# A change to a kernel

A Trainium2 kernel in raw Bass. Each change is traced through the code before it is run; then its result is given, and at the end why.

## The inputs

From the reference program:

~~~python
D_MODEL = 1024
BATCH = 1
SEQ = 512
DEPTH = 2
DN_HEADS = 4
DN_DK = 128
DN_DV = 128
DN_CONV = 4
DN_CHUNK = 64
DN_WIDTH = DN_HEADS * DN_DV
POOL_WINDOWS = (2, 4, 8, 16)
POOL_GROUP = 128
POOL_WIDTH = POOL_GROUP * len(POOL_WINDOWS)
SA_HEADS = 4
SA_HEAD_DIM = 128
SA_WIDTH = SA_HEADS * SA_HEAD_DIM
IDX_HEADS = 4
IDX_DIM = 64
TOPK_MAX = 256
Q_BLOCK = 128
ROPE_THETA = 10000.0
NORM_EPS = 1e-6
N_BRANCH = 3
BRANCH_WIDTH = 512
SPLIT_SIZES = (DN_WIDTH, DN_WIDTH, DN_WIDTH, DN_WIDTH, DN_HEADS, DN_HEADS,
               POOL_WIDTH, POOL_WIDTH,
               SA_WIDTH, SA_WIDTH, SA_WIDTH, SA_WIDTH, IDX_HEADS * IDX_DIM, IDX_DIM, IDX_HEADS,
               N_BRANCH * D_MODEL)
IN_WIDTH = sum(SPLIT_SIZES)
DEPTH_2 = 1
N_HEADS = 8
N_KV = 2
HEAD_DIM = 64
HPG = N_HEADS // N_KV
NSA_WIDTH = N_HEADS * HEAD_DIM
KV_WIDTH = N_KV * HEAD_DIM
ROPE_DIM = HEAD_DIM // 4
ROPE_THETA_2 = 500000.0
CMP_BLOCK = 32
CMP_STRIDE = 16
SLC_BLOCK = 64
N_SLC = 16
WINDOW = 512
def setup_inputs(seed=0):
    out = dict(first_inputs(seed))
    for name, value in second_inputs(seed + 1).items():
        if name != "x":
            out[name + "_2"] = value
    return out
def setup_inputs(seed=0):
    import zlib
    import numpy as np
    out = dict(_drawn_inputs(seed))
    spreads = {}
    factors = {'gate_b': 8.0,
     'dn_onorm': 5.524,
     'q_norm': 8.0,
     'k_norm': 8.0,
     'norm1_w_2': 8.0,
     'q_norm_w_2': 8.0,
     'k_norm_w_2': 21.816,
     'phi_k_pos_2': 64.0,
     'phi_v_pos_2': 194.68,
     'conv_b_2': 11.097,
     'lru_ba_2': 64.0,
     'lru_bx_2': 47.536,
     'norm2_w_2': 19.763}
    for name, (base, spread) in spreads.items():
        noise = np.random.default_rng([zlib.crc32(name.encode()), seed]).standard_normal(out[name].shape)
        drawn = base * np.exp(spread * noise) if base else spread * noise
        out[name] = jnp.asarray(drawn.astype(out[name].dtype))
    for name, factor in factors.items():
        out[name] = (out[name] * factor).astype(out[name].dtype)
    return out
~~~

## The kernel

This version passes the check below. Parts that the changes do not touch are left out, as marked.

~~~python
import math
from contextlib import ExitStack
import numpy as np
import concourse.bass as bass
from concourse import mybir
F32 = mybir.dt.float32
F32R = mybir.dt.float32r
ACT = mybir.ActivationFunctionType
ALU = mybir.AluOpType
AXX = mybir.AxisListType.X
T = 512
D = 1024
# ... lines 13 to 72 left out
    for n, key in enumerate(keys):
# ... lines 74 to 115 left out
        self.at, self.parts, self.n = {}, [], 0
    def add(self, name, a):
        a = np.asarray(a, np.float32)
        a = a.reshape(128, -1)
        self.at[name] = (self.n, self.n + a.shape[1])
        self.parts.append(a)
        self.n += a.shape[1]
    def array(self):
        return np.ascontiguousarray(np.concatenate(self.parts, axis=1))
def rope_np(seq, dim, theta):
    inv = theta ** (-np.arange(0, dim, 2, dtype=np.float32) / np.float32(dim))
    ang = np.arange(seq, dtype=np.float32)[:, None] * inv[None, :].astype(np.float32)
    return np.cos(ang).astype(np.float32), np.sin(ang).astype(np.float32)
def constants():
# ... lines 130 to 139 stand in the diff
    c.add("reset", reset)
    cnt = np.zeros((4, 16), np.float32)
    for g, w in enumerate((2, 4, 8, 16)):
        cnt[g] = np.float32(1.0) / np.minimum(np.arange(1, 17), w).astype(np.float32)
    c.add("count", np.broadcast_to(cnt[None], (128, 4, 16)))
    c.add("eps", np.full((128, 1), EPS))
# ... lines 146 to 175 left out
    at, n = {}, 0
# ... lines 177 to 184 left out
        at[name] = (n, n + k)
        n += k
    return at, n
def pack_columns(I):
    at, n = column_names()
# ... lines 190 to 210 left out
    swapped = np.concatenate([np.arange(8, 16), np.arange(8), np.arange(16, 64)])
# ... lines 212 to 217 left out
    put("lam", chunks(I["lru_lambda_2"][0]))
# ... lines 219 to 222 left out
    def then_inc(self, sem, n=1):
        return self
NOTHING = Nothing()
SHARED = {
    "pe_heads": "dn_mm tp gl h_g h_kk dn_up on_up h_w h_kv h_r h_uw sc_w sc_s sc_o on_mm",
    "pe_rows": "norm_mm qk_mean q2_mm k2_mm pl_mm lru_mm",
    "pe_attend": "sel_mm sp_s sp_t sp_o ns_s ns_t ns_o cm_s cm_t",
    "pe_compress": "ph_mm c_tr c_out ck_mm",
# ... lines 231 to 243 stand in the diff
    "dve_sums": "acc acc2 f_sq",
# ... lines 245 to 248 left out
        self.nc, self.stack, self.counting = nc, stack, True
# ... lines 250 to 262 left out
    def sig(self, name, *key, by=1):
        s = self.sem(name)
        if not name.startswith("free"):
            of = SEM_OF.get(name, name)
            self.n[of] = self.n.get(of, 0) + by
            if self.counting:
                assert (name, key) not in self.value, (name, key)
                self.value[(name, key)] = self.n[of]
        if self.counting:
            assert (name, key) not in self.used, (name, key)
            self.used.add((name, key))
        assert (name, key) in self.value, (name, key)
        return s, by
    def dma(self, name, *key):
        return self.sig(name, *key, by=16)
    def at(self, name, *key):
        return (None, 0) if self.counting else (self.sem(name), self.value[(name, key)])
# ... lines 280 to 287 left out
    def wait_ge(self, sem, value):
        if self.e is not None and self.passed.get(sem.name, 0) < value:
            self.passed[sem.name] = value
            self.e.wait_ge(sem, value)
    def dma(self, out, in_):
        return NOTHING if self.e is None else self.e.dma_start(out, in_)
class Vec(Lane):
    def tt(self, out, a, b, op):
        return NOTHING if self.e is None else self.e.tensor_tensor(out, a, b, op)
    def ts(self, out, a, s1, op0, s2=None, op1=None):
        if self.e is None:
            return NOTHING
        if s2 is None:
            return self.e.tensor_scalar(out, a, s1, None, op0)
        return self.e.tensor_scalar(out, a, s1, s2, op0, op1)
    def stt(self, out, a, s, b, op0, op1):
        return NOTHING if self.e is None else self.e.scalar_tensor_tensor(out=out, in0=a, scalar=s, in1=b, op0=op0, op1=op1)
    def cp(self, out, a):
        return NOTHING if self.e is None else self.e.tensor_copy(out, a)
# ... lines 307 to 320 left out
class Act(Lane):
    both = False
    def act(self, out, a, func, scale=1.0, bias=None, acc=None):
        if self.e is None:
            return NOTHING
        if func == ACT.Ln and not self.both:
            self.e.preload_act_table_set("natural_log_exp_and_others")
        if func in (ACT.Ln, ACT.Tanh):
            self.both = func == ACT.Ln
        kw = {}
        if bias is not None:
            kw["bias"] = bias
        if acc is not None:
            kw["accum_out"] = acc
        return self.e.activation(out, a, func, scale=scale, **kw)
    def cp(self, out, a):
        return NOTHING if self.e is None else self.e.activation(out, a, ACT.Copy)
    def tables(self):
        self.both = True
# ... lines 340 to 342 left out
    def mm(self, out, lhsT, rhs, start, stop, share=False):
        return NOTHING if self.e is None else self.e.matmul(out, lhsT, rhs, start=start, stop=stop, skip_group_check=share)
# ... lines 345 to 366 left out
def lagged(jobs):
    live = []
    def advance():
        live[:] = [g for g in live if next(g, "end") != "end"]
    for product, follow in jobs:
        next(product)
        advance()
        yield
        next(product, None)
        advance()
        if next(follow, "end") != "end":
            live.append(follow)
        yield
    while live:
        advance()
        yield
def idle(n):
    for _ in range(n):
        yield
def both(a, b):
    while True:
        x, y = next(a, "end"), next(b, "end")
        if x == "end" and y == "end":
            return
        yield
RSTD = (ACT.Ln, ACT.Exp)
def build(nc, units, consts, tabA, tabB, cols, poolw, lruw, phi1, phi2, x_in, x_out, cpack, apack, bpack):
    keys = plan()
    place = {key: n for n, key in enumerate(keys)}
    n_units = len(keys)
    n_cst = cpack.at["causal"][0]
    names, _ = column_names()
    ctx = ExitStack()
    bk = Counts(nc, ctx)
    sig, dma, at, nth = bk.sig, bk.dma, bk.at, bk.nth
    def done(*key):
        return at("unit", place[key])
    def sb(name, shape, dt=F32, stack=ctx):
# ... lines 405 to 414 stand in the diff
    wh = [sb(f"wh{i}", [128, U], F32R) for i in range(NS)]
    wl = [sb(f"wl{i}", [128, U], F32R) for i in range(NS)]
    nacc, nr = sb("nacc", [128, T]), sb("nr", [128, T])
    sCs = ExitStack()
    sCr = sb("sCr", [128, 2, 4, 128], F32R, stack=sCs)
    sCs.close()
    pads = sb("pads", [128, 2, 16 + T])
    pad = [pads[:, i, :] for i in range(2)]
# ... lines 423 to 426 left out
    cd_d = consts[:, n_cst:cpack.n]
# ... lines 428 to 432 left out
    layer = []
    for l in range(2):
        L = Tiles()
        layer.append(L)
        xstack.close()
        lay, dn, dtmp, p3, p4 = ExitStack(), ExitStack(), ExitStack(), ExitStack(), ExitStack()
        L.yA = sb(f"yA{l}", [128, 4, T], stack=lay)
        L.bias3 = sb(f"bias{l}", [128, 256 + 384 + 512], stack=lay)
        L.wi = sb(f"wi{l}", [128, 4, 4], stack=lay)
        L.qi, L.ki = sb(f"qi{l}", [128, 2, T], stack=dn), sb(f"ki{l}", [128, T], stack=dn)
        L.rw = sb(f"rw{l}", [128, T], stack=dn)
        L.tpc = sb(f"tpc{l}", [128, 2, 4, 4], stack=dn)
        L.gcol = sb(f"gcol{l}", [128, 2, 4, 4], stack=dn)
        L.egl = sb(f"egl{l}", [128, 4, 4], stack=dn)
        L.qf, L.kf, L.vf = [sb(f"{n}f{l}", [128, 4, T], stack=dn) for n in "qkv"]
        L.hb2 = sb(f"hb{l}", [128, 24], stack=dn)
        L.aT = sb(f"aT{l}", [128, 4, 4, 128], stack=dtmp)
        L.lT = sb(f"lT{l}", [128, 4, 4, 128], stack=dtmp)
        L.kd = L.lT
        L.ik, L.iks = [L.lT[:, c, :, :].rearrange("p a b -> p (a b)") for c in range(2)]
        L.X0 = sb(f"X0{l}", [128, 4, 4, 128], stack=dtmp)
        L.vn, L.Sx = L.X0[:, 0, :, :], [L.X0[:, 1 + i, :, :] for i in range(2)]
        L.XT0 = sb(f"XT0{l}", [128, 4, 4, 128], stack=dtmp)
        L.Y = [sb(f"Y{e}{l}", [128, T], stack=dtmp) for e in range(2)]
        L.ER = sb(f"ER{l}", [128, 4, T], stack=dtmp)
        L.E, L.R = [L.ER[:, e, :] for e in range(2)], [L.ER[:, 2 + e, :] for e in range(2)]
        kv = sb(f"kv{l}", [128, 4, T], stack=dtmp)
        L.kb, L.vb = [kv[:, e, :] for e in range(2)], [kv[:, 2 + e, :] for e in range(2)]
        L.M, L.inv = kv[:, 0:2, :].rearrange("p a (j i) -> p (a j) i", i=32), kv[:, 2:4, :]
        L.X, L.XT = L.inv[:, 0, :].rearrange("p (i c) -> p i c", c=16), L.inv[:, 1, :].rearrange("p (c i) -> p c i", i=32)
        L.aa4 = L.E + L.R
        L.aa4k = [L.aT[:, c, :, :].rearrange("p a b -> p (a b)") for c in range(4)]
# ... lines 465 to 470 stand in the diff
        sb(f"dr_index{l}", [128, 3, T], stack=dr)
        L.rwr = sb(f"rwr{l}", [128, T], F32R, stack=dr)
        sb(f"dr_small{l}", [128, 80], stack=dr)
        sb(f"dr_q{l}", [128, 4, T], stack=dr)
        L.kfr, L.vfr = [sb(f"{n}fr{l}", [128, 4, T], F32R, stack=dr) for n in "kv"]
        dr.close()
        lr = ExitStack()
        L.Lxr = [sb(f"Lxr{l}{i}", [128, T], F32R, stack=lr) for i in range(3)]
        lr.close()
        L.Lx = [sb(f"Lx{l}{i}", [128, T], stack=p3) for i in range(3)]
        L.qs, L.ks = [sb(f"{n}{l}", [128, 4, T], stack=p3) for n in ("qs", "ks")]
        sb(f"gapa{l}", [128, 80], stack=p3)
        L.acc = sb(f"acc{l}", [128, 8, T], stack=p3)
        L.cdg = sb(f"cdg{l}", [128, 128], stack=p3)
        L.pw = sb(f"pw{l}", [128, 4, 128], stack=p3)
        L.m8 = sb(f"m8{l}", [128, 16], stack=p3)
        L.st2 = sb(f"stat{l}", [128, 8], stack=p3)
        L.gt = [sb(f"gt{l}0", [128, T], stack=p3)]
        sb(f"gapy{l}", [128, 104], stack=p3)
        L.yh, L.yl = [sb(f"{n}{l}", [128, 4, T], F32R, stack=p3) for n in ("yh", "yl")]
        L.vs, L.zc = [sb(f"{n}{l}", [128, 4, T], stack=p3) for n in ("vs", "zc")]
        L.Px = sb(f"Px{l}", [128, 5 * 384], stack=p3)
# ... lines 493 to 495 left out
        L.mh, L.ml = [sb(f"{n}{l}", [128, 8, T], F32R, stack=p4) for n in ("mh", "ml")]
# ... lines 497 to 503 left out
    k2 = sb("k2", [128, 2, T], stack=b2)
    vt = sb("vt", [128, 4, 280], stack=b2)
    gs = sb("gs", [128, 4, 24], stack=b2)
# ... lines 507 to 512 left out
    oh, ol = [sb(n, [128, 8, T], F32R, stack=ov) for n in ("oh", "ol")]
# ... lines 514 to 517 left out
    lts = sb("lt", [128, 4, T], stack=b2)
    lt = [lts[:, i, :] for i in range(4)]
# ... lines 520 to 546 left out
    yh2, yl2 = oh[:, 0:4, :], ol[:, 0:4, :]
    xts["A"], xts["B"] = xts[1], xt2
    xcs, rr, ii, aa, gy = [lt[0], nacc], lt[1], lt[2], lt[3], nr
    kept_tiles = [kept4[:, i, :] for i in range(4)] + [nacc, nr, tmp[0], tmp[1]]
    raw = {w: (hh, hl) for w in ("in", 0, "A")} | {"B": (oh, ol)}
    def C(name):
        a, b = cpack.at[name]
        return cst[:, a:b]
# ... lines 555 to 557 left out
    def TB(name):
        a, b = bpack.at[name]
# ... lines 560 to 566 stand in the diff
    wide = lambda ap: ap.unsqueeze(1).broadcast_to([128, 4, 128])
    sq4 = lambda i: slice(128 * i, 128 * i + 128)
# ... lines 569 to 573 left out
    feeds = {"in": "n0", 0: "n1", "A": "nA", "B": "nB"}
    blocks4 = [(h, b) for h in range(4) for b in range(4)]
    heads2 = [(b, j, c, 2 if b < 2 else 1) for b in range(4) for j in range(2) for c in range(0, 4, 2 if b < 2 else 1)]
    ends2 = {n: (b, j) for n, (b, j, c, w) in enumerate(heads2) if c + w == 4}
    sC5 = sC.rearrange("p (g b c n) -> p g b c n", g=2, b=4, c=4)
    sC3 = sC.rearrange("p (h n) -> p h n", n=32)[:, :, 0:31]
    G2 = [slice(0, 64), slice(64, 128)]
# ... lines 581 to 588 left out
    def row_tiles(c):
        return tmp[c % 2], pad[c % 2][:, 16:16 + T], (nacc, nr)[c % 2]
# ... lines 591 to 603 left out
    def low(g, k):
# ... lines 605 to 607 left out
    def tensor_program(e):
        pe = Ten(e)
        used, held = [0], [()] * 8
        def take(*key):
# ... lines 612 to 614 left out
            pe.wait_ge(*at("lo", n))
            return n
        def bank(b, *key):
            if held[b]:
                pe.wait_ge(*at(f"free{b}", *held[b]))
            held[b] = key
            bk.turn(f"free{b}", *key)
            return banks[b][:]
        def prod3(out, n, w, xh, xl, first, last):
# ... lines 624 to 629 stand in the diff
            for k in range(8):
                pe.wait_ge(*low(g, k))
                t = prod3(o, n, sq4(k), hh[:, k, :], hl[:, k, :], k == 0, k == 7)
                if k == 3:
                    yield
            t.then_inc(*sig("unit", n))
        def quad(key, frees, ready, xh, xl, after_k=None, then=None):
            start = 0
            if key == ("gq", 0):
# ... lines 639 to 653 left out
                pe.wait_ge(*at("lo", n))
            for k in range(start, 8):
# ... lines 656 to 665 left out
                t.then_inc(*(sig("unit", n) if k % 2 else sig("pass", *key, k)))
                if k == after_k:
# ... lines 668 to 676 stand in the diff
                t = pe.mm(out[:, sq4(i)], lhsT[:, sq4(i)], rhs(i), True, True)
            return t
# ... lines 679 to 683 left out
                    pass
        def proj(l):
# ... lines 686 to 693 stand in the diff
                for kind, i in rows_and_gates():
                    if kind == "row":
                        yield tile(("p", l, 3080 + 128 * i), row_bank(i), ("qk", l, i), g), row(i)
                    else:
                        yield tile(gate_key(l, i), gate_bank(i), ("gate", l, i), g), idle(1)
            yield from lagged(jobs())
        def sums(b, x, name, *key):
            o = bank(b, name, *key)
            for c, q in enumerate(Q4):
                t = pe.mm(o[q, :], ones[:, 0:32], x[c][:], True, True)
# ... lines 704 to 821 left out
        def front3(l):
# ... lines 823 to 852 left out
            def jobs():
                for i in range(4):
                    yield tile(("p", l, 2568 + 128 * i), 0, ("pg", l, i), g), idle(1)
                    yield tile(("p", l, 2056 + 128 * i), 1, ("pl", l, i), g), pooled(i)
                for c in range(4):
                    yield tile(("p", l, 1536 + 128 * c), c % 2, ("ga", l, c), g), idle(1)
# ... lines 859 to 909 left out
                t.then_inc(*sig("unit", n))
# ... lines 911 to 934 stand in the diff
                        pe.mm(o, hh[:, k, sq4(b)], wh[i][:, w], k == 0, False)
                        pe.mm(o, hl[:, k, sq4(b)], wh[i][:, w], False, False)
                        t = pe.mm(o, hh[:, k, sq4(b)], wl[i][:, w], False, k == 7)
# ... lines 938 to 944 stand in the diff
            yield
            o = bank(4, "ge")
            pe.wait_ge(*at("cz", 1))
            for i in range(8):
                pe.wait_ge(*at(f"ph{i % 3}", i))
                for k in range(2):
                    for j, r in enumerate(G2):
# ... lines 952 to 986 left out
                p = tile(("c2", 1304 + 128 * c), 0, ("xc", c), "nA")
# ... lines 988 to 993 left out
                p = tile(("c2", 2328 + 128 * c), gelu_bank(c), ("g1", c), "nA")
# ... lines 995 to 998 left out
            p = tile(("c2", 4376), 0, ("gm", 0), "nA")
# ... lines 1000 to 1007 left out
                yield from tile(("c2", 4376 + 128 * m), m % 2, ("gm", m), "nA")
# ... lines 1009 to 1011 left out
                    yield from tile(("c2", 4760 + 128 * m), (m + 3) % 2, ("gm", m + 3), "nA")
                    yield
                if m > 5:
                    yield from tile(("c2", 3352 + 128 * (m - 2)), m % 2, ("kept", m - 2), "nA")
# ... lines 1016 to 1026 left out
                yield from tile(("c2", 3352 + 128 * m), m % 2, ("kept", m), "nA")
                yield
        def nsa():
# ... lines 1030 to 1048 left out
            def turned(n):
                b, j, c, w = u[n]
                for g in range(2):
                    o = bank(5 + g, "ns_p", n, g)
                    pe.wait_ge(*at("ns_n", n, g))
                    for i in range(b + 1):
                        for k in range(w):
                            x = 128 * (b + 1) * k + 128 * i
                            t = pe.tr(o[:, sq4(w * i + k)], Ln2r[2 * (n % 2) + g][:, x:x + 128], identr[:])
                    t.then_inc(*sig("ns_t", n, g))
# ... lines 1059 to 1137 left out
    def scalar_program(e):
        ac = Act(e)
        used, split = [0], [0]
        def ahead(n):
            while split[0] < min(n, n_units):
# ... lines 1143 to 1147 left out
                ac.cp(wh[u % NS][:], stage[u % NS][:]).then_inc(*sig("hi", u))
# ... lines 1149 to 1153 left out
        def tile(key):
            take(*key)
            yield
        def rnorm(out, src, b, ln_key, name, *key, scale=1.0):
            ac.act(out, src, ACT.Ln, scale, eps).then_inc(*sig(f"free{b}", *ln_key))
# ... lines 1159 to 1162 left out
        def square(w, k):
            x = xts[w][:, k, :]
            if k == 0:
                ac.act(norm_sum(w)[:], x, ACT.Square, D ** -0.5).then_inc(*sig("sq", w, 0))
            else:
                if k > 4:
                    ac.wait_ge(*at("nacc", w, k - 4))
                ac.act(tmp[k % 4][:], x, ACT.Square, D ** -0.5).then_inc(*sig("sq", w, k))
# ... lines 1171 to 1176 stand in the diff
                else:
                    ahead(used[0] + AHEAD - 1)
                if not rooted and 2 * j > turn_of[w]:
                    ac.wait_ge(*at("norm_mm", w))
                    ac.act(nr[:], banks[7][:], ACT.Ln, 1.0, eps).then_inc(*sig("free7", "norm", w))
                    ac.wait_ge(*at("free7", "norm", w))
# ... lines 1183 to 1185 left out
                while rooted and split_k < 2 * j:
# ... lines 1187 to 1189 left out
                    ac.cp(hh[:, k, :], tmp[k % 4][:]).then_inc(*sig("hh", g, k))
# ... lines 1191 to 1202 left out
        def front1(l):
# ... lines 1204 to 1208 left out
            for c in range(12):
# ... lines 1210 to 1218 left out
                if c == 0:
                    ac.wait_ge(*done("small", l))
                    ac.cp(L.ik[64:128, :], banks[4][64:128, :]).then_inc(*sig("ik", l))
# ... lines 1222 to 1225 left out
                ac.act(th[:], cv[:], ACT.Tanh, 0.5).then_inc(*sig("conv_th", l, c))
                if c >= 4:
                    f, h = c // 4 - 1, c % 4
                    ac.wait_ge(*at("conv_v", l, c - 4, 4))
                    ac.act((L.aa4, L.aa4k)[f][h][:], (L.qf, L.kf)[f][:, h, :], ACT.Square, 0.5).then_inc(*sig("dn_sq", l, f, h))
        def proj(l):
            def index_q(c):
                x = row_tiles(c)[0]
                if c == 0:
                    ac.wait_ge(*at("conv_v", l, 11, 4))
                ac.wait_ge(*done("p", l, 5128 + 128 * c))
                ac.cp(x[:], banks[c][:]).then_inc(*sig(f"free{c}", "iq", l, c))
                yield
            def row(c):
                b, (x, _, x2) = row_bank(c), row_tiles(c)
                ac.wait_ge(*done("p", l, 3080 + 128 * c))
                if c < 2:
                    ac.wait_ge(*at("qi", l, c))
                else:
                    ac.wait_ge(*at(f"spill{c % 2}", "qk", l, c - 2))
# ... lines 1246 to 1251 stand in the diff
                yield
            def gate_of(j):
                ac.wait_ge(*done(*gate_key(l, j)))
                ac.wait_ge(*(at("conv_v", l, 11, 4) if j < 6 else at(f"spill{gate_at(j)}", "gate", l, j - 2)))
                gate(l, j)
                yield
            def jobs():
                for c in range(2):
                    yield tile(("p", l, 5128 + 128 * c)), index_q(c)
                for kind, i in rows_and_gates():
                    if kind == "row":
                        yield tile(("p", l, 3080 + 128 * i)), row(i)
                    else:
                        yield tile(gate_key(l, i)), gate_of(i)
            yield from lagged(jobs())
        def delta(l):
            L, aa4 = layer[l], layer[l].aa4
            ac.wait_ge(*at("hb2", l))
# ... lines 1270 to 1274 left out
            ac.wait_ge(*at("small_v", l, 1))
# ... lines 1276 to 1353 left out
        def front3(l):
# ... lines 1355 to 1398 left out
            def jobs():
                for g in range(4):
                    yield tile(("p", l, 2568 + 128 * g)), gate_of(g)
                    yield tile(("p", l, 2056 + 128 * g)), pooled(g)
                for c in range(4):
                    yield tile(("p", l, 1536 + 128 * c)), gated(c)
# ... lines 1405 to 1427 left out
        def sparse(l):
# ... lines 1429 to 1431 left out
            for n in range(len(u) + 4):
                if 2 <= n <= len(u) + 1:
# ... lines 1434 to 1437 left out
                    ac.cp(to, banks[s][:, 0:128 * (b + 1)].rearrange("p (a b) -> p a b", b=128)).then_inc(*sig(f"free{s}", "sp_p", l, n - 2))
# ... lines 1439 to 1444 left out
        def out(key, w):
            for j in range(4):
                take(key[0] + "q", *key[1:], j)
            for m in range(8):
                if m >= 4:
                    take(*key, m)
# ... lines 1451 to 1458 stand in the diff
            yield
            yield
        def proj2():
            def query(c):
# ... lines 1463 to 1469 stand in the diff
                yield
            def key(j):
                x = onT[:, j, :]
# ... lines 1473 to 1479 stand in the diff
            yield from lagged(jobs())
            for j in range(3):
                take("v2", j)
                for b in range(4):
                    if j == 2:
                        ac.wait_ge(*(at("vtok2", b) if b < 3 else done("v2", 2)))
                        ac.cp(vt[:, b, :], banks[b][:, 0:280]).then_inc(*sig(f"free{b}", "vt", b))
                        ac.wait_ge(*at(f"free{b}", "vt", b))
                        ac.act(gs[:, b, :], vt[:, b, 256:280], ACT.Tanh, 0.5).then_inc(*sig("gs_a", b))
                yield
        def compress():
            yield from idle(3 + 8)
            ac.wait_ge(*at("ph_mm", 7))
            ac.cp(ge[0][:], banks[4][:, 0:256]).then_inc(*sig("free4", "ge"))
            ac.wait_ge(*at("free4", "ge"))
            ac.act(ge[1][:], ge[0][:], ACT.Square).then_inc(*sig("cg_a", 0))
# ... lines 1496 to 1701 left out
        lam = col[:, names["lam"][0]:names["lam"][1]]
# ... lines 1703 to 1716 left out
    def vector_program(e):
        dv = Vec(e)
        def low_half(out, src, high, feed, k):
            dv.wait_ge(*at("hh", feed, k))
            dv.tt(out, src, high.bitcast(F32), ALU.subtract).then_inc(*sig("hl", feed, k))
        def square(w, k):
            if k > 0:
                dv.wait_ge(*at("sq", w, k))
                if k > 1:
                    dv.wait_ge(*at("nacc", w, k - 1))
                a = norm_sum(w)
                dv.tt(nacc[:] if k == 7 else a[:], a[:], tmp[k % 4][:], ALU.add).then_inc(*sig("nacc", w, k))
        def raw_low(w, k):
            dv.wait_ge(*at("xh", w, k))
# ... lines 1731 to 1736 stand in the diff
                    if k >= 4:
                        dv.wait_ge(*at("hh", g, k - 4))
                        dv.wait_ge(*low(g, k - 4))
# ... lines 1740 to 1743 left out
        def halve(g, low, high, acc, m):
            dv.wait_ge(*at("hh", g, m))
            dv.stt(low[:, m, :], acc[:, m, :], 0.5, high[:, m, :].bitcast(F32), ALU.mult, ALU.subtract).then_inc(*sig("hl", g, m))
        def rope(out, src, rotated, s1, cos, sin, free, name, *key):
            dv.tt(s1, rotated, sin, ALU.mult).then_inc(*sig(*free))
            dv.tt(out, src, cos, ALU.mult).then_inc(*sig("rope", name, *key))
            dv.wait_ge(*at(*free))
            dv.wait_ge(*at("rope", name, *key))
            dv.tt(out, out, s1, ALU.add).then_inc(*sig(name, *key))
        def index(out, x, xs, swapped, name, *key):
            dv.wait_ge(*swapped)
            dv.tt(out, x[:], TA("cosI"), ALU.mult).then_inc(*sig("rope", name, *key, 0))
            dv.tt(xs, xs, TA("sinI"), ALU.mult).then_inc(*sig("rope", name, *key, 1))
            dv.wait_ge(*at("rope", name, *key, 1))
            dv.tt(out, out, xs, ALU.add).then_inc(*sig(name, *key))
        def front1(l):
# ... lines 1760 to 1778 left out
            for c in range(12):
                b = 4 + (c + 1) % 4
                cv, th = conv_tiles(c)
                dv.wait_ge(*at("conv_0", l, c))
                for i in range(1, 4):
                    if i > 1:
                        dv.wait_ge(*at("conv_v", l, c, i - 1))
                    t = dv.stt(cv[:, i:T], banks[b][:, 0:T - i], K(f"conv{l}", 4 * c + 3 - i), cv[:, i:T], ALU.mult, ALU.add)
                    t.then_inc(*(sig("conv_v", l, c, i) if i < 3 else sig(f"free{b}", "conv", l, c)))
                small(c)
                dv.wait_ge(*at("conv_th", l, c))
                dv.stt((L.qf, L.kf, L.vf)[c // 4][:, c % 4, :], th[:], 1.0, cv[:], ALU.add, ALU.mult).then_inc(*sig("conv_v", l, c, 4))
        def proj(l):
            L = layer[l]
# ... lines 1793 to 1796 left out
            def index_q(c):
                x, xs, _ = row_tiles(c)
                yield
                yield
                index(L.qi[:, c, :], x, xs, at(f"swap{c}", "iq", l, 96), "qi", l, c)
            def row(c):
# ... lines 1803 to 1812 stand in the diff
                dv.wait_ge(*at("qk_n", l, c, 2))
                dv.wait_ge(*at("qk_r", l, c))
                dv.tt(x[:], x[:], x2[:], ALU.mult).then_inc(*sig("qk_o", l, c))
            def jobs():
                for c in range(2):
                    yield idle(1), index_q(c)
                for kind, i in rows_and_gates():
                    yield idle(1), row(i) if kind == "row" else idle(1)
            yield from lagged(jobs())
        def delta(l):
            L, aa4 = layer[l], layer[l].aa4
            yield
            for f in range(2):
# ... lines 1826 to 1832 left out
                if f == 0:
                    z1, z2 = L.Y
                    dv.wait_ge(*at("small_a", l, 3))
                    dv.wait_ge(*at("small_v", l, 1))
                    dv.stt(z1[R1, :], z1[R1, :], 0.0, z2[R1, :], ALU.max, ALU.add).then_inc(*sig("small_v", l, 2))
# ... lines 1838 to 1980 left out
        def front3(l):
# ... lines 1982 to 2037 left out
            def jobs():
                for g in range(4):
                    yield idle(1), gate_of(g)
                    yield idle(1), pooled(g)
                for c in range(4):
                    yield idle(1), gated(c)
# ... lines 2044 to 2073 left out
        def sparse(l):
            L, u = layer[l], blocks4
            yield from idle(8)
            for n in range(len(u) + 4):
# ... lines 2078 to 2081 left out
                if n < len(u):
# ... lines 2083 to 2092 left out
                    dv.ts(x, x, sm, ALU.mult).then_inc(*sig("sp_n", l, n))
# ... lines 2094 to 2108 left out
        def proj2():
            dv.wait_ge(*at("tab", "B"))
# ... lines 2111 to 2121 stand in the diff
                dv.wait_ge(*at(*name, 2))
                dv.wait_ge(*root)
                dv.tt(out, out, a, ALU.mult).then_inc(*sig(*last))
# ... lines 2125 to 2135 stand in the diff
            yield from lagged(jobs())
            for j in range(3):
                if j < 2:
                    windows(j)
                else:
                    for b in range(4):
                        dv.wait_ge(*at("gs_a", b))
                        dv.ts(gs[:, b, :], gs[:, b, :], 1.0, ALU.add, 0.5, ALU.mult).then_inc(*sig("gs", b))
# ... lines 2144 to 2300 left out
        def squares_low(half, j):
            dv.wait_ge(*at("fh", half, j))
            dv.tt(fl[:, j, :], tmp[j % 4][:], fh[:, j, :].bitcast(F32), ALU.subtract).then_inc(*sig("fl", half, j))
        def ffn():
            for half in range(2):
                for j in range(16):
                    r = tmp[j % 4]
                    if half == 0 and j < 4:
                        dv.wait_ge(*low("nB", 4 + j))
# ... lines 2310 to 2316 left out
                for m in range(8):
                    x = xt2[:, m, :]
                    dv.wait_ge(*done("f2", 2 * half + 1, m))
                    if half == 1:
# ... lines 2321 to 2326 stand in the diff
            if k > 0:
                square("in", k - 1)
        square("in", 7)
        dv.wait_ge(*at("consts"))
        dv.set(colx[:], 0.0).then_inc(*sig("colx"))
        dv.cp(identr[:], ident).then_inc(*sig("identr"))
        for l in range(2):
            L = layer[l]
            norm(("in", 0)[l])
# ... lines 2336 to 2342 left out
        lam = col[:, names["lam"][0]:names["lam"][1]]
        ba, bx = [col[:, names[n][0]:names[n][1]] for n in ("ba", "bx")]
        dv.wait_ge(*at("colx"))
        dv.ts(lc[:, 8:16], lam, -1.0, ALU.mult, 0.0, ALU.max).then_inc(*sig("lam", 0))
        dv.wait_ge(*at("lam_a", 2))
        dv.wait_ge(*at("lam", 0))
        dv.tt(lc[:, 8:16], lc[:, 8:16], lc[:, 0:8], ALU.add).then_inc(*sig("lam", 1))
        dv.wait_ge(*at("lam", 1))
# ... lines 2351 to 2370 left out
    def pool_program(e):
# ... lines 2372 to 2385 left out
        def tile():
            take()
            yield
        def norm(w):
            g = feeds[w]
            last = max(4, turn_of[w] + 1) // 2 + 1
# ... lines 2392 to 2437 left out
        for l in range(2):
            norm(("in", 0)[l])
            take(13)
            def jobs():
                for _ in range(30):
                    yield tile(), idle(1)
# ... lines 2444 to 2451 left out
    def sync_program(e):
# ... lines 2453 to 2465 left out
        def tile():
            take()
            yield
        def proj(l):
# ... lines 2470 to 2489 left out
            def jobs():
                for c in range(2):
                    yield tile(), index_q(c)
                for kind, i in rows_and_gates():
                    yield tile(), row(i) if kind == "row" else gate(i)
# ... lines 2495 to 2538 left out
        def proj2():
# ... lines 2540 to 2548 left out
            def key(j):
                sp.wait_ge(*at(f"free{6 + j}", "k2", j))
                swap8(k2[:, j, :], onT[:, j, :], f"swapk{j}")
                yield
            def jobs():
                for j in range(4):
                    yield tile(), plain(j) if j < 2 else key(j - 2)
# ... lines 2556 to 2678 left out
def layouts(I):
    x = np.ascontiguousarray(I["x"][0].reshape(T, 8, 128).transpose(2, 1, 0))
    cpack, apack, bpack = constants(), tables_a(), tables_b()
# ... lines 2682 to 2702 left out
~~~

## The check

Each version is built for the chip and then run in the instruction-level simulator with its race detector on. The run must end, and the outputs must be finite and agree with the reference within bounds. A version can fail by a data race, a semaphore race, a deadlock, NaN or inf, wrong values, a read of memory that it has not written, or a refusal by the build. The simulator fills memory that was never written with NaN and refuses most reads of bytes that still belong to an earlier tile. The race detector takes semaphore waits and drains, with what follows from them, as order. Queue order serves between TensorE's matmuls and transposes, except in the row-tile case below; on another engine it does not order a compute instruction's write after an earlier compute instruction's read, whatever the distance. It also counts as data races, when nothing orders them, two engines on one PSUM bank and 32-partition quadrant, reads included; two matmuls from different row tiles of one tiling mode into one bank and quadrant; and two Pool instructions in which different Q7 cores both read or both write the same 16 partitions, the cores being counted from each operand's start partition. A wait on an engine's compute instruction covers its earlier compute instructions. Most reads of SBUF or PSUM bytes last written under another tensor's name are refused, padding included.

## Change 1, to the kernel above

~~~diff
--- before.py
+++ after.py
@@ -130,10 +130,7 @@
     c = Packed()
     i = np.arange(128)
     c.add("ident", np.eye(128))
-    c.add("ones", np.ones((128, 128)))
-    c.add("mean", np.full((128, 128), 1.0 / 128.0))
     c.add("first", np.broadcast_to(i[:, None] % 32 == 0, (128, 128)))
-    c.add("blk", (i[:, None] // 64 == i[None, :] // 64))
     c.add("decay", np.where(i[:, None] <= i[None, :], 0.0, NEG))
     reset = np.ones((128, T))
     reset[:, ::128] = 0.0
@@ -231,13 +228,13 @@
     "pe_tiles": "vtok vtok2 br nup",
     "act_small": "small_a lam_a",
     "act_heads": "dn_sq dn_r on_sq on_r egl gexp h_eg h_dt h_vb h_xt",
-    "act_rows": "pl_p qk_sq qk_r q2_sq q2_r k2_sq k2_r conv_0 conv2_0 conv_th zc_a pl_a ga_a gelu_a rec_a",
+    "act_rows": "sum_hi qk_hi q2_hi k2_hi pl_p qk_sq qk_r q2_sq q2_r k2_sq k2_r conv_0 conv2_0 conv_th zc_a pl_a ga_a gelu_a rec_a",
     "act_attend": "sel_r sp_e ns_e cm_e gs_a",
     "act_compress": "cg_a ck_sq ck_r",
     "pool_zero": "vcz0 sC0",
-    "dve_small": "colx identr rw0 hb2 small_v hn gcol lam kz0 gs",
+    "dve_small": "exact colx identr rw0 hb2 small_v hn gcol lam kz0 gs",
     "dve_heads": "h_e h_n h_k vn0 sc_e inv",
-    "dve_rows": "qi ki qk_n qk_o q2_n q2r k2_n k2r rope conv_v conv2 gelu rec_v",
+    "dve_rows": "sum_lo qk_lo q2_lo k2_lo qi ki qk_n qk_o q2_n q2r k2_n k2r rope conv_v conv2 gelu rec_v",
     "dve_attend": "top sel sp_r sp_n ns_r ns_n cm_v cm_n",
     "dve_pool": "pl_v pl_m pl_u pl_z yAg",
     "dve_compress": "cz cg ck_n kcr",
@@ -405,10 +402,14 @@
         return stack.enter_context(nc.sbuf_tensor(name, shape, dt))
     banks = [ctx.enter_context(nc.psum_tensor(f"bank{i}", [128, 512], F32)) for i in range(8)]
     cst = sb("cst", [128, n_cst])
+    onesr, meanr, blkr = [sb(n, [128, 128], F32R) for n in ("onesr", "meanr", "blkr")]
     identr = sb("identr", [128, 128], F32R)
     col = sb("col", [128, cols.shape[1]])
     colx = sb("colx", [128, 96])
     hh, hl = sb("hh", [128, 8, T], F32R), sb("hl", [128, 8, T], F32R)
+    tms = ExitStack()
+    tmpr = [sb(f"tmpr{i}", [128, T], F32R, stack=tms) for i in range(2)]
+    tms.close()
     tmp = [sb(f"tmp{i}", [128, T]) for i in range(4)]
     NS, AHEAD = 3, 3
     stage = [sb(f"st{i}", [128, U]) for i in range(NS)]
@@ -465,6 +466,7 @@
         L.m8s = sb(f"m8s{l}", [128, 8], stack=dtmp)
         L.scs = sb(f"scs{l}", [128, T], stack=dtmp)
         L.cdiag = sb(f"cdiag{l}", [128, 128], stack=dtmp)
+        L.sqh, L.sql = [sb(f"{n}{l}", [128, T], F32R, stack=dtmp) for n in ("sqh", "sql")]
         dtmp.close()
         dn.close()
         dr = ExitStack()
@@ -560,7 +562,8 @@
         return tabs[:, a:b]
     def K(name, i=0, rows=slice(0, 128)):
         return col[rows, names[name][0] + i:names[name][0] + i + 1]
-    ident, ones, mean, blk, eps = C("ident"), C("ones"), C("mean"), C("blk"), C("eps")
+    ident, eps = C("ident"), C("eps")
+    ones, blk = onesr[:].bitcast(F32), blkr[:].bitcast(F32)
     first = C("first")
     lc = colx[:, 8:48]
     f4 = lambda ap: ap.rearrange("p (a b) -> p a b", a=4)
@@ -624,6 +627,9 @@
             pe.mm(out, wh[n % NS][:, w], xh, first, False)
             pe.mm(out, wh[n % NS][:, w], xl, False, False)
             return pe.mm(out, wl[n % NS][:, w], xh, False, last)
+        def summed(out, exact, high, low):
+            pe.mm(out, exact, high, True, False)
+            return pe.mm(out, exact, low, False, True)
         def tile(key, b, free, g):
             n = take(*key)
             o = bank(b, *free)
@@ -668,9 +674,13 @@
                     then()
         def norm(w, frees):
             def total():
-                pe.wait_ge(*at("consts"))
-                pe.wait_ge(*at("nacc", w, 7))
-                pe.mm(bank(7, "norm", w), ones, nacc[:], True, True).then_inc(*sig("norm_mm", w))
+                pe.wait_ge(*at("exact"))
+                if w == "in":
+                    pe.wait_ge(*at("nacc", w, 7))
+                    pe.mm(bank(7, "norm", w), ones, nacc[:], True, True).then_inc(*sig("norm_mm", w))
+                else:
+                    pe.wait_ge(*at("sum_lo", w))
+                    summed(bank(7, "norm", w), onesr[:], tmpr[0][:], tmpr[1][:]).then_inc(*sig("norm_mm", w))
             quad(quads[w], frees, lambda k: at("xl", w, k), *raw[w], turn_of[w], total)
         def blocks(out, lhsT, rhs):
             for i in range(4):
@@ -686,8 +696,9 @@
             g = f"n{l}"
             def row(c):
                 yield
-                pe.wait_ge(*at("qk_sq", l, c))
-                pe.mm(bank(3, "qk_mean", l, c), mean, row_tiles(c)[2][:], True, True).then_inc(*sig("qk_mean", l, c))
+                yield
+                pe.wait_ge(*at("qk_lo", l, c))
+                summed(bank(3, "qk_mean", l, c), meanr[:], layer[l].sqh[:], layer[l].sql[:]).then_inc(*sig("qk_mean", l, c))
             def jobs():
                 for c in range(2):
                     yield tile(("p", l, 5128 + 128 * c), c, ("iq", l, c), g), idle(1)
@@ -911,24 +922,23 @@
         def proj2():
             def query(c):
                 yield
-                pe.wait_ge(*at("q2_sq", c))
-                pe.mm(bank(4, "q2_mm", c), blk, tmp[c % 2][:], True, True).then_inc(*sig("q2_mm", c))
+                yield
+                pe.wait_ge(*at("q2_lo", c))
+                summed(bank(4, "q2_mm", c), blkr[:], oh[:, c, :], ol[:, c, :]).then_inc(*sig("q2_mm", c))
             def key(j):
                 yield
-                pe.wait_ge(*at("k2_sq", j))
-                pe.mm(bank(5, "k2_mm", j), blk, tmp[2 + j][:], True, True).then_inc(*sig("k2_mm", j))
-            def jobs():
-                for j in range(4):
-                    yield (tile(("c2", (512, 640, 768, 1024)[j]), 6 + j % 2, (("kv", "k2")[j // 2], j % 2), "nA"),
-                           both(query(j), idle(1) if j < 2 else key(j - 2)))
-            yield from lagged(jobs())
-            for b in range(4):
-                bank(b, "vt", b)
-            for j in range(3):
+                yield
+                pe.wait_ge(*at("k2_lo", j))
+                summed(bank(5, "k2_mm", j), blkr[:], oh[:, 4 + j, :], ol[:, 4 + j, :]).then_inc(*sig("k2_mm", j))
+            def tokens(j):
                 n = take("v2", j)
                 i = n % NS
                 k0, k1 = 3 * j, min(8, 3 * j + 3)
                 for b in range(4):
+                    if j == 0:
+                        bank(b, "vt", b)
+                    if b == 2:
+                        yield
                     o = banks[b][:, 0:280]
                     for k in range(k0, k1):
                         w = slice(280 * (k - k0), 280 * (k - k0) + 280)
@@ -938,7 +948,13 @@
                     if j == 2 and b < 3:
                         t.then_inc(*sig("vtok2", b))
                 t.then_inc(*sig("unit", n))
-                yield
+            def jobs():
+                for j in range(4):
+                    yield (tile(("c2", (512, 640, 768, 1024)[j]), 6 + j % 2, (("kv", "k2")[j // 2], j % 2), "nA"),
+                           both(query(j), idle(1) if j < 2 else key(j - 2)))
+                for j in range(3):
+                    yield tokens(j), idle(1)
+            yield from lagged(jobs())
         def compress():
             yield
             yield
@@ -1171,6 +1187,9 @@
         def norm(w):
             key, g = quads[w], feeds[w]
             rooted, split_k = False, 0
+            if w != "in":
+                ac.wait_ge(*at("nacc", w, 7))
+                ac.cp(tmpr[0][:], nacc[:]).then_inc(*sig("sum_hi", w))
             for j in range(5):
                 if j < 4:
                     take(*key, j)
@@ -1246,6 +1265,10 @@
                 ac.cp(x[:], banks[b][:]).then_inc(*sig(f"free{b}", "qk", l, c))
                 ac.wait_ge(*at(f"free{b}", "qk", l, c))
                 ac.act(x2[:], x[:], ACT.Square).then_inc(*sig("qk_sq", l, c))
+                if c > 0:
+                    ac.wait_ge(*at("qk_mean", l, c - 1))
+                ac.act(layer[l].sqh[:], x[:], ACT.Square).then_inc(*sig("qk_hi", l, c))
+                yield
                 yield
                 ac.wait_ge(*at("qk_mean", l, c))
                 rnorm(x2[:], banks[3][:], 3, ("qk_mean", l, c), "qk_r", l, c)
@@ -1451,8 +1474,10 @@
                 ac.wait_ge(*at(f"free{m}", "x", w, m))
                 square("A" if w == 1 else w, m)
                 raw_high("A" if w == 1 else w, m)
-        def headnorm(x, a, width, sq, mm, b, r):
+        def headnorm(x, a, width, sq, mm, b, r, high, hi):
             ac.act(a[:, 0:width], x, ACT.Square, 0.125).then_inc(*sig(*sq))
+            ac.act(high, x, ACT.Square, 0.125).then_inc(*sig(*hi))
+            yield
             yield
             ac.wait_ge(*at(*mm))
             rnorm(a[:, 0:width], banks[b][:, 0:width], b, mm, *r)
@@ -1463,7 +1488,7 @@
                 ac.wait_ge(*at(f"free{c}", "q2", c))
                 if c >= 2:
                     ac.wait_ge(*at("q2r", c - 2))
-                yield from headnorm(lt[c][:], tmp[c % 2], T, ("q2_sq", c), ("q2_mm", c), 4, ("q2_r", c))
+                yield from headnorm(lt[c][:], tmp[c % 2], T, ("q2_sq", c), ("q2_mm", c), 4, ("q2_r", c), oh[:, c, :], ("q2_hi", c))
             def plain(j):
                 ac.wait_ge(*done("c2", (512, 640)[j]))
                 ac.cp((kc, vc)[j][:], banks[6 + j][:]).then_inc(*sig(f"free{6 + j}", "kv", j))
@@ -1473,7 +1498,7 @@
                 ac.wait_ge(*done("c2", (768, 1024)[j]))
                 ac.cp(x, banks[6 + j][:]).then_inc(*sig(f"free{6 + j}", "k2", j))
                 ac.wait_ge(*at(f"free{6 + j}", "k2", j))
-                yield from headnorm(x, tmp[2 + j], T, ("k2_sq", j), ("k2_mm", j), 5, ("k2_r", j))
+                yield from headnorm(x, tmp[2 + j], T, ("k2_sq", j), ("k2_mm", j), 5, ("k2_r", j), oh[:, 4 + j, :], ("k2_hi", j))
             def jobs():
                 for j in range(4):
                     yield tile(("c2", (512, 640, 768, 1024)[j])), both(query(j), plain(j) if j < 2 else key(j - 2))
@@ -1731,6 +1756,9 @@
             dv.stt(raw[w][1][:, k, :], xts[w][:, k, :], K(norm_of[w], k), raw[w][0][:, k, :].bitcast(F32), ALU.mult, ALU.subtract).then_inc(*sig("xl", w, k))
         def norm(w):
             x, g = xts[w], feeds[w]
+            if w != "in":
+                dv.wait_ge(*at("sum_hi", w))
+                dv.tt(tmpr[1][:], nacc[:], tmpr[0][:].bitcast(F32), ALU.subtract).then_inc(*sig("sum_lo", w))
             dv.wait_ge(*at("nrb", w))
             for k in range(9):
                 if k < 8:
@@ -1803,10 +1831,12 @@
                 x, xs, x2 = row_tiles(c)
                 w = "q" if c < 4 else "k"
                 yield
+                dv.wait_ge(*at("qk_hi", l, c))
+                dv.tt(L.sql[:], x2[:], L.sqh[:].bitcast(F32), ALU.subtract).then_inc(*sig("qk_lo", l, c))
                 dv.wait_ge(*at(f"swap{c % 2}", "qk", l, c, 64))
-                dv.wait_ge(*at("qk_sq", l, c))
                 dv.stt(x[:], x[:], K(f"{w}n{l}"), TA("cosA"), ALU.mult, ALU.mult).then_inc(*sig("qk_n", l, c, 0))
                 dv.stt(xs, xs, K(f"{w}swap{l}"), TA("sinA"), ALU.mult, ALU.mult).then_inc(*sig("qk_n", l, c, 1))
+                yield
                 yield
                 dv.wait_ge(*at("qk_n", l, c, 1))
                 dv.tt(x[:], x[:], xs, ALU.add).then_inc(*sig("qk_n", l, c, 2))
@@ -2111,11 +2141,13 @@
             for c in range(4):
                 dv.wait_ge(*quad_done(c, "q2q"))
                 dv.tt(lt[c][:], banks[c][:], nr[:], ALU.mult).then_inc(*sig(f"free{c}", "q2", c))
-            def turned(out, x, w, ws, cos, sin, a, name, swapped, squared, root, last):
+            def turned(out, x, w, ws, cos, sin, a, name, swapped, squared, root, last, low, high, lo):
+                dv.wait_ge(*squared)
+                dv.tt(low, a, high.bitcast(F32), ALU.subtract).then_inc(*sig(*lo))
                 dv.wait_ge(*swapped)
-                dv.wait_ge(*squared)
                 dv.stt(x, x, w, cos, ALU.mult, ALU.mult).then_inc(*sig(*name, 0))
                 dv.stt(out, out, ws, sin, ALU.mult, ALU.mult).then_inc(*sig(*name, 1))
+                yield
                 yield
                 dv.wait_ge(*at(*name, 1))
                 dv.tt(out, out, x, ALU.add).then_inc(*sig(*name, 2))
@@ -2125,11 +2157,11 @@
             def query(c):
                 yield
                 yield from turned(q2[:, c, :], lt[c][:], K("qn2"), K("qswap2"), TB("cos"), TB("sin"), tmp[c % 2][:],
-                                  ("q2_n", c), at("swapq", 72), at("q2_sq", c), at("q2_r", c), ("q2r", c))
+                                  ("q2_n", c), at("swapq", 72), at("q2_hi", c), at("q2_r", c), ("q2r", c), ol[:, c, :], oh[:, c, :], ("q2_lo", c))
             def key(j):
                 yield
                 yield from turned(k2[:, j, :], onT[:, j, :], K("kn2", 1 + j), K("kswap2", 1 + j), TB("cos"), TB("sin"), tmp[2 + j][:],
-                                  ("k2_n", j), at(f"swapk{j}", 72), at("k2_sq", j), at("k2_r", j), ("k2r", j))
+                                  ("k2_n", j), at(f"swapk{j}", 72), at("k2_hi", j), at("k2_r", j), ("k2r", j), ol[:, 4 + j, :], oh[:, 4 + j, :], ("k2_lo", j))
             def jobs():
                 for j in range(4):
                     yield idle(1), both(query(j), idle(1) if j < 2 else key(j - 2))
@@ -2321,6 +2353,14 @@
                         dv.wait_ge(*at(f"free{m % 4}", "f2", 0, m))
                     dv.tt(x, x, banks[m % 4][:], ALU.add).then_inc(*sig(f"free{m % 4}", "f2", half, m))
         dv.set(pad[1][:], 0.0).then_inc(*sig("warm"))
+        zero = pad[1]
+        dv.wait_ge(*at("warm"))
+        dv.ts(onesr[:], zero[:, 0:128], 1.0, ALU.add)
+        dv.ts(meanr[:], zero[:, 0:128], 1.0 / 128.0, ALU.add)
+        for g, r in enumerate(G2):
+            for f, c in enumerate(G2):
+                t = dv.ts(blkr[r, c], zero[r, c], float(f == g), ALU.add)
+        t.then_inc(*sig("exact"))
         dv.wait_ge(*at("col"))
         for k in range(8):
             raw_low("in", k)
~~~

### Trace

**1. Hunks in order.**
- `constants()` drops `ones`, `mean` and `blk`, which is 384 columns of `cst`.
- `SHARED` adds `sum_hi qk_hi q2_hi k2_hi` to `act_rows`, `exact` to `dve_small`, and `sum_lo qk_lo q2_lo k2_lo` to `dve_rows`.
- New F32R tiles are `onesr`, `meanr` and `blkr` [128,128], plus `tmpr[0..1]`, which share bytes with `tmp[0..1]`. `L.sqh` and `L.sql` [128,512] go at the end of `dtmp`.
- `ones` and `blk` become F32 bitcasts.
- Tensor: `summed`; `norm.total` waits on `exact` instead of `consts`; rows and heads use two F32R matmuls, one yield later; the value tokens become jobs over banks 0-3.
- Scalar: high copies into `tmpr[0]`, `sqh` and `oh`, with one more yield.
- Vector: low halves into `tmpr[1]`, `sql` and `ol`, with one more yield; the preamble builds the three constants.

**2. Space.** `cst` loses 384*4 = 1536 B per partition and the three tiles add 1536 B. `tmpr` is allocated under `tms`, which closes before `tmp`, so it adds nothing. `dtmp` grows by 2*2048 = 4096 B. The printed `lay` + `dn` + `dtmp` come to about 106 KB after the change. `U`, the columns and the tables are left out, so no total can be formed.

**3. Preamble.** `dv.set(pad[1][:], 0.0)` signals `warm`, and `dv.wait_ge(*at("warm"))` precedes the reads. `onesr` = 0+1, `meanr` = 0+1/128, and `blkr[r, c]` is 1.0 on the two diagonal 64-blocks and 0.0 off them. All four blocks are written. Each instruction has one SBUF input. Only the last one increments `exact`, and a wait on it covers the earlier ones. All three values are exact in F32R.

**4. Semaphore groups.** Every added name is signalled by the engine of its group: `sum_hi` by Scalar, `sum_lo` and `exact` by Vector. Values come from `self.n[of]` in that engine's own emission order, so the shared count stays monotone with one writer.

**5. Norm for 0, A, B.** Could `tmpr[0]` overwrite a `tmp[0]` still being read? The last square in `tmp[0]` is k=4, added by Vector before `nacc` 7, and Scalar waits on `at("nacc", w, 7)`. `tmp[1]` held k=5, added on Vector before the same event, which Vector reaches through `sum_hi`. The matmul waits on `sum_lo`, later than `sum_hi`. Vector's next writes of `tmp` wait on `nrb`, which follows `norm_mm`. Both operands are F32R, and each is written under its own name. Scalar has issued `square` for m=7 in `out` before its norm, so the `nacc` 7 wait does not depend on a later Scalar instruction.

**6. The removed `consts` wait.** Which accesses relied on it?
- Tensor: the first norm now reads `onesr`, covered by `exact`. Transposes with `identr` follow the Vector copy, which stands after `dv.wait_ge(*at("consts"))`. Later tensor work waits on Vector products such as `qk_lo`, also after that wait.
- Scalar: `ac.act(nr[:], banks[7][:], ACT.Ln, 1.0, eps)` waits on `norm_mm` of "in", and `eps` lies in `cst`. Formerly `norm_mm` carried `consts`. Now it carries `exact` and `nacc` 7, both before Vector's own `consts` wait.
- Scalar's opening lines are left out, so whether it waits on `consts` itself cannot be read. If it does not, this is a race of a DMA write with the bias read. The point stays open.

**7. Rows in `proj`, trips c = 0, 1, 7.** Scalar copies x, squares it to `x2` and then to `sqh`. Vector waits on `qk_hi`, which covers `qk_sq`, and writes `sql = x2 - sqh`. Tensor waits on `qk_lo` and multiplies. For c=1 Scalar waits on `qk_mean` 0 before `sqh`, and Vector's write of `sql` follows `qk_hi` 1, so the matmul's reads of both are finished. The same holds at c=7. `rnorm` overwrites `x2` after `qk_mean`, which implies that Vector's subtraction is done. The `stt` into x follows `qk_hi`, hence after both squares read it. The removed `qk_sq` wait is therefore implied.

**8. Can the later slot deadlock?** For a row ending job J, Vector's low is at J+1 first half, Tensor's sum at J+1 second half, and Scalar's `rnorm` at J+1 second half. Vector's final product is at J+2 first half. Scalar's c+1 start comes after that advance in `lagged`, so `qk_mean` c is already queued. `spill` of c-2 needs Vector at J+2 first half, and Scalar asks for it later, at the start of row c. Each dependency points backwards or within one slot in usable order.

**9. `proj2`.** `oh` and `ol` slots 0-3 serve the queries and 4-5 the keys, each written once, so no reuse wait is needed. The low half reads `a` after `q2_hi`, and `rnorm` rewrites `a` after `q2_mm`. Scalar wrote the high squares and Vector the low ones, both as F32R. Slots 4 and 5 follow the same pattern through `k2_hi`, `k2_lo` and `k2_mm`. Earlier use of `oh` for this pass lies in left-out lines.

**10. Tokens as jobs.** `bank(b, "vt", b)` runs once per bank at j=0 and waits on `free{b}` of `q2`, issued at the start of Vector's `proj2`. The sums use banks 4 and 5, so their start flags do not touch the open groups in banks 0-3. `q2_mm` 3 now follows tokens(0) second half, while Scalar's `take("v2", 0)` follows that sum. Does unit v2 0 get split? `AHEAD = 3`, and the split runs ahead of use through `ahead(...)`, so an earlier take should have covered it; the body of `take` is left out. Tokens(1) comes after the last sum, so it cannot join a cycle.

**11. Values.** High plus low recovers the FP32 square to far below the bound, with exact constants. The raw "in" norm keeps its FP32 product.

**12. Weighing.** The printed rewrites are closed by `qk_mean` c-1, `nacc` 7, `qk_hi` and `q2_hi`. The riskiest access is Scalar's read of `eps` in the first norm, whose inherited order went with the `consts` wait. It is a race only if Scalar has no wait of its own in the unseen opening, and no printed line proves that. No printed fault is certain, so a pass is the likelier forecast, with a data race as the main alternative.

Verdict before the run: it passes the check (chance of passing: 61 in 100).

### Result

The version passed the check. It also gave the right result on a Trainium2 chip.

## Why change 1 passed

A near version read memory that it had not written, or went out of bounds:

~~~text
RuntimeError: Attempt to read data for sbuf tensor cstr (id: 6) accessed memory that's potentially conflicting with
  - cst (line 405, 
~~~

From that version to this one (the hunks that bear on the fault; one other is left out):

~~~diff
--- before.py
+++ after.py
@@ -236,5 +233,5 @@
     "act_compress": "cg_a ck_sq ck_r",
     "pool_zero": "vcz0 sC0",
-    "dve_small": "colx identr rw0 hb2 small_v hn gcol lam kz0 gs",
+    "dve_small": "exact colx identr rw0 hb2 small_v hn gcol lam kz0 gs",
     "dve_heads": "h_e h_n h_k vn0 sc_e inv",
     "dve_rows": "sum_lo qk_lo q2_lo k2_lo qi ki qk_n qk_o q2_n q2r k2_n k2r rope conv_v conv2 gelu rec_v",
@@ -405,8 +402,6 @@
         return stack.enter_context(nc.sbuf_tensor(name, shape, dt))
     banks = [ctx.enter_context(nc.psum_tensor(f"bank{i}", [128, 512], F32)) for i in range(8)]
-    crs = ExitStack()
-    cstr = sb("cstr", [128, 640], F32R, stack=crs)
-    crs.close()
     cst = sb("cst", [128, n_cst])
+    onesr, meanr, blkr = [sb(n, [128, 128], F32R) for n in ("onesr", "meanr", "blkr")]
     identr = sb("identr", [128, 128], F32R)
     col = sb("col", [128, cols.shape[1]])
@@ -568,6 +563,6 @@
     def K(name, i=0, rows=slice(0, 128)):
         return col[rows, names[name][0] + i:names[name][0] + i + 1]
-    ident, ones, mean, blk, eps = C("ident"), C("ones"), C("mean"), C("blk"), C("eps")
-    onesr, meanr, blkr = [cstr[:, cpack.at[n][0]:cpack.at[n][1]] for n in ("ones", "mean", "blk")]
+    ident, eps = C("ident"), C("eps")
+    ones, blk = onesr[:].bitcast(F32), blkr[:].bitcast(F32)
     first = C("first")
     lc = colx[:, 8:48]
@@ -680,5 +675,5 @@
         def norm(w, frees):
             def total():
-                pe.wait_ge(*at("consts"))
+                pe.wait_ge(*at("exact"))
                 if w == "in":
                     pe.wait_ge(*at("nacc", w, 7))
@@ -686,5 +681,5 @@
                 else:
                     pe.wait_ge(*at("sum_lo", w))
-                    summed(bank(7, "norm", w), onesr, tmpr[0][:], tmpr[1][:]).then_inc(*sig("norm_mm", w))
+                    summed(bank(7, "norm", w), onesr[:], tmpr[0][:], tmpr[1][:]).then_inc(*sig("norm_mm", w))
             quad(quads[w], frees, lambda k: at("xl", w, k), *raw[w], turn_of[w], total)
         def blocks(out, lhsT, rhs):
@@ -704,5 +699,5 @@
                 yield
                 pe.wait_ge(*at("qk_lo", l, c))
-                summed(bank(3, "qk_mean", l, c), meanr, layer[l].sqh[:], layer[l].sql[:]).then_inc(*sig("qk_mean", l, c))
+                summed(bank(3, "qk_mean", l, c), meanr[:], layer[l].sqh[:], layer[l].sql[:]).then_inc(*sig("qk_mean", l, c))
             def jobs():
                 for c in range(2):
@@ -930,10 +925,10 @@
                 yield
                 pe.wait_ge(*at("q2_lo", c))
-                summed(bank(4, "q2_mm", c), blkr, oh[:, c, :], ol[:, c, :]).then_inc(*sig("q2_mm", c))
+                summed(bank(4, "q2_mm", c), blkr[:], oh[:, c, :], ol[:, c, :]).then_inc(*sig("q2_mm", c))
             def key(j):
                 yield
                 yield
                 pe.wait_ge(*at("k2_lo", j))
-                summed(bank(5, "k2_mm", j), blkr, oh[:, 4 + j, :], ol[:, 4 + j, :]).then_inc(*sig("k2_mm", j))
+                summed(bank(5, "k2_mm", j), blkr[:], oh[:, 4 + j, :], ol[:, 4 + j, :]).then_inc(*sig("k2_mm", j))
             def tokens(j):
                 n = take("v2", j)
@@ -2359,4 +2354,12 @@
                     dv.tt(x, x, banks[m % 4][:], ALU.add).then_inc(*sig(f"free{m % 4}", "f2", half, m))
         dv.set(pad[1][:], 0.0).then_inc(*sig("warm"))
+        zero = pad[1]
+        dv.wait_ge(*at("warm"))
+        dv.ts(onesr[:], zero[:, 0:128], 1.0, ALU.add)
+        dv.ts(meanr[:], zero[:, 0:128], 1.0 / 128.0, ALU.add)
+        for g, r in enumerate(G2):
+            for f, c in enumerate(G2):
+                t = dv.ts(blkr[r, c], zero[r, c], float(f == g), ALU.add)
+        t.then_inc(*sig("exact"))
         dv.wait_ge(*at("col"))
         for k in range(8):
~~~

The change is easiest to break at the new F32R constants. `onesr`, `meanr` and `blkr` are separate F32R tiles, and Vector writes each under its own name: `dv.ts(onesr[:], zero[:, 0:128], 1.0, ALU.add)`, the same for `meanr`, and four writes that fill `blkr`. The last one signals `exact`, which covers the earlier writes. Tensor waits with `pe.wait_ge(*at("exact"))` before its first norm sum. `ones` and `blk` are bitcasts of these tiles, so the FP32 reads also stay under the names written.

The near version made `cstr` `[128, 640]` in a stack closed just before `cst` was allocated, so the two overlapped. It took `onesr`, `meanr` and `blkr` as slices of `cstr`, while no printed line writes under `cstr`. Its message names a read of `cstr` conflicting with `cst`. The rule is the check's own: most reads of bytes last written under another tensor's name are refused. The first such read is likely `meanr` in the `qk_mean` sum of layer 0, since the "in" norm reads `ones` from `cst` and the other norms come later; the message as printed does not name the instruction.

`tmpr` also shares bytes with `tmp`, but Scalar's `ac.cp(tmpr[0][:], nacc[:])` and Vector's `dv.tt(tmpr[1][:], ...)` write it before `summed` reads it.

The trace in hindsight. Step 3 decided it: all three constants are written before `exact`. Step 5 did the same for `tmpr`, "each is written under its own name". Step 3 did not raise the name rule for the constants, and step 12 called the `eps` read the riskiest, which is not where the near version broke. The recounts hold: 1536 B out and in, 4096 B more in `dtmp`, and 105984 B for the printed `lay`, `dn` and `dtmp`. Step 6 left the `eps` order open because Scalar's opening is not printed; the simulator pass reports no race there, though the ordering line stays unseen. Steps 9 and 10 also rested on left-out lines (earlier use of `oh` and `ol`, the body of `take`), and step 11's bound on a guess; the pass settles these for this version.

To carry over. When matmul constants move to another dtype, check that every slice read under the new tensor name was written under that name, not through an overlapping allocation, and that the reader waits on the last of those writes.
